# A change to a kernel

A Trainium2 kernel in raw Bass. Each change is traced through the code before it is run; then its result is given, and at the end why.

## The inputs

From the reference program:

~~~python
D_MODEL = 1024
BATCH = 1
SEQ = 512
DEPTH = 1
HG_HEADS = 8
HG_DK = 128
HG_DV = D_MODEL // HG_HEADS
HG_KWIDTH = HG_HEADS * HG_DK
HG_VWIDTH = HG_HEADS * HG_DV
HG_CHUNK = 64
AT_Q_HEADS = 16
AT_KV_HEADS = 4
AT_HEAD_DIM = D_MODEL // AT_Q_HEADS
AT_GROUP = AT_Q_HEADS // AT_KV_HEADS
WINDOW = 128
AT_BLOCK = WINDOW
AT_QWIDTH = AT_Q_HEADS * AT_HEAD_DIM
AT_KVWIDTH = AT_KV_HEADS * AT_HEAD_DIM
N_EXPERTS = 32
TOP_K = 4
D_FF_EXPERT = D_MODEL
SWIGLU_LIMIT = 7.0
SWIGLU_ALPHA = 1.702
MOE_BLOCK = 128
NORM_EPS = 1e-5
IN_SIZES = (HG_KWIDTH, HG_KWIDTH, HG_KWIDTH, HG_VWIDTH, HG_VWIDTH, AT_QWIDTH, AT_KVWIDTH, AT_KVWIDTH, D_MODEL, D_MODEL)
IN_WIDTH = sum(IN_SIZES)
IN_SPLITS = tuple(int(c) for c in np.cumsum(IN_SIZES)[:-1])
kernel_name = 'hybrid_hgrn2_swa_moe_encoder_block'
_drawn_inputs = setup_inputs
def setup_inputs(seed: int = 0) -> dict:
    key = jax.random.key(seed)
    ks = jax.random.split(key, 16)
    f32 = jnp.float32
    def nrm(k, shape, scale):
        return scale * jax.random.normal(k, shape, f32)
    x = jax.random.normal(ks[0], (BATCH, SEQ, D_MODEL), f32)
    norm_mix_gain = 1.0 + nrm(ks[1], (DEPTH, D_MODEL), 0.01)
    w_in = nrm(ks[2], (DEPTH, D_MODEL, IN_WIDTH), D_MODEL ** -0.5)
    hg_lb_fwd = nrm(ks[3], (DEPTH + 1, HG_KWIDTH), 0.1)
    hg_lb_bwd = nrm(ks[4], (DEPTH + 1, HG_KWIDTH), 0.1)
    hg_norm_gain = 1.0 + nrm(ks[5], (DEPTH, HG_DV), 0.01)
    attn_sink = nrm(ks[6], (DEPTH, AT_Q_HEADS), 0.5)
    w_out = nrm(ks[7], (DEPTH, D_MODEL, D_MODEL), D_MODEL ** -0.5)
    norm_ffn_gain = 1.0 + nrm(ks[8], (DEPTH, D_MODEL), 0.01)
    w_router = nrm(ks[9], (DEPTH, D_MODEL, N_EXPERTS), D_MODEL ** -0.5)
    b_router = nrm(ks[10], (DEPTH, N_EXPERTS), 0.01)
    w_up_gate = nrm(ks[11], (DEPTH, N_EXPERTS, D_MODEL, 2 * D_FF_EXPERT), D_MODEL ** -0.5)
    b_up_gate = nrm(ks[12], (DEPTH, N_EXPERTS, 2 * D_FF_EXPERT), 0.01)
    w_down = nrm(ks[13], (DEPTH, N_EXPERTS, D_FF_EXPERT, D_MODEL), D_FF_EXPERT ** -0.5)
    b_down = nrm(ks[14], (DEPTH, N_EXPERTS, D_MODEL), 0.01)
    final_norm_gain = 1.0 + nrm(ks[15], (D_MODEL,), 0.01)
    return {'x': x, 'norm_mix_gain': norm_mix_gain, 'w_in': w_in, 'hg_lb_fwd': hg_lb_fwd,
            'hg_lb_bwd': hg_lb_bwd, 'hg_norm_gain': hg_norm_gain, 'attn_sink': attn_sink,
            'w_out': w_out, 'norm_ffn_gain': norm_ffn_gain, 'w_router': w_router,
            'b_router': b_router, 'w_up_gate': w_up_gate, 'b_up_gate': b_up_gate,
            'w_down': w_down, 'b_down': b_down, 'final_norm_gain': final_norm_gain}
def setup_inputs(seed=0):
    import zlib
    import numpy as np
    out = dict(_drawn_inputs(seed))
    spreads = {}
    factors = {'hg_lb_fwd': 3.345,
     'hg_lb_bwd': 3.364,
     'hg_norm_gain': 2.938,
     'b_up_gate': 8.0,
     'b_down': 8.0,
     'final_norm_gain': 5.719}
    for name, (base, spread) in spreads.items():
        noise = np.random.default_rng([zlib.crc32(name.encode()), seed]).standard_normal(out[name].shape)
        drawn = base * np.exp(spread * noise) if base else spread * noise
        out[name] = __import__('jax').numpy.asarray(drawn.astype(out[name].dtype))
    for name, factor in factors.items():
        out[name] = (out[name] * factor).astype(out[name].dtype)
    return out
~~~

## The kernel

This version passes the check below. Parts that the changes do not touch are left out, as marked.

~~~python
from contextlib import ExitStack
import numpy as np
import concourse.bass as bass
from concourse import mybir
F32, F32R, BF16 = mybir.dt.float32, mybir.dt.float32r, mybir.dt.bfloat16
I32, U32 = mybir.dt.int32, mybir.dt.uint32
ALU, ACT, AX = mybir.AluOpType, mybir.ActivationFunctionType, mybir.AxisListType
P = 128
T, D = 512, 1024
NT, KD = T // P, D // P
NH = 8
CH = 64
NCH = T // CH
QH, KVH, DH = 16, 4, 64
# ... lines 15 to 20 stand in the diff
MAXOVER = T * TOPK // BLK - 1
LIMIT, ALPHA = 7.0, 1.702
# ... lines 23 to 25 left out
C_Q, C_FF, C_FB, C_V, C_G = 0, D, 2 * D, 3 * D, 4 * D
C_AQ = 5 * D
# ... lines 28 to 59 left out
def build(nc, x, norm_mix_gain, w_in, hg_lb_fwd, hg_lb_bwd, hg_norm_gain, attn_sink, w_out,
# ... lines 61 to 69 left out
    def sb(name, shape, dt=F32):
        size = int(np.prod(shape[1:])) * (2 if dt == BF16 else 4)
        t = nc.alloc_sbuf_tensor_at(name, shape, dt, offset=at[0])
        at[0] += -(-size // 32) * 32
        return t
# ... lines 75 to 123 left out
    assert at[0] <= 229368, at[0]
    at[0] = front_work
# ... lines 126 to 137 stand in the diff
    hres = sb("hres", [P, NT, D])
    bias = sb("bias", [3 * NE, 3 * D], BF16)
    tab = sb("tab", [P, NE * NB, 2], I32)
# ... lines 141 to 145 left out
    done = sb("done", [P, 1])
# ... lines 147 to 179 left out
    xTH = sb("xTH", [P, KD, P], F32R)
    xTL = sb("xTL", [P, KD, P], F32R)
    gcl = sb("gcl", [P, FF]); ucl = sb("ucl", [P, FF]); sg = sb("sg", [P, FF]); actv = sb("actv", [P, FF])
    aTH = sb("aTH", [P, KD, P], F32R)
    aTL = sb("aTL", [P, KD, P], F32R)
# ... lines 185 to 194 left out
    bank = [nc_psum[:, i * 512:(i + 1) * 512] for i in range(8)]
    def sem(name):
        return nc.alloc_semaphore(name)
    def sems(name, n):
        return [sem(f"{name}{i}") for i in range(n)]
    ident = cst[:, K_ID:K_TF]
    gain_mix = [vecs[:, R_NG + k:R_NG + k + 1] for k in range(KD)]
    def mm3(ps, lh, ll, rh, rl, start, stop):
        nc.tensor.matmul(ps, lh, rh, start=start, stop=False)
        nc.tensor.matmul(ps, lh, rl, start=False, stop=False)
# ... lines 205 to 211 stand in the diff
    vecT_done, vec_ready, lb_step, lb_exp = sem("vecT_done"), sem("vec_ready"), sem("lb_step"), sem("lb_exp")
    zeroed = sem("zeroed")
    w_hi, w_lo, proj_done = sem("w_hi"), sem("w_lo"), sem("proj_done")
    kd_ready, av_ready = sem("kd_ready"), sem("av_ready")
    th_ready, f_ready, k_ready, ln_ready, cum_ready = sem("th_ready"), sem("f_ready"), sem("k_ready"), sem("ln_ready"), sem("cum_ready")
    q_ready, ec_ready, dc_ready, qk_ready = sem("q_ready"), sem("ec_ready"), sem("dc_ready"), sem("qk_ready")
    kT_done, kt_ready, sc_done, sc_ready = sem("kT_done"), sem("kt_ready"), sem("sc_done"), sem("sc_ready")
    U_done, st_ready, o_done = sem("U_done"), sem("st_ready"), sem("o_done")
    tht_ready, v_ready, ts_free, G1_step, G1_ready, vab_ready = sem("tht_ready"), sem("v_ready"), sem("ts_free"), sem("G1_step"), sem("G1_ready"), sem("vab_ready")
    osq_ready, oms_step, osd_ready, ors_ready, og_ready, mg_ready = sem("osq_ready"), sem("oms_step"), sem("osd_ready"), sem("ors_ready"), sem("og_ready"), sem("mg_ready")
    aq_ready, kcur_ready, vcur_ready = sem("aq_ready"), sem("kcur_ready"), sem("vcur_ready")
    s_done, s_ready, mx_ready, nm_ready, p_ready = sem("s_done"), sem("s_ready"), sem("mx_ready"), sem("nm_ready"), sem("p_ready")
    pT_done, pT_ready, att_done = sem("pT_done"), sem("pT_ready"), sem("att_done")
    se_ready, l_step, att_step, ma_ready = sem("se_ready"), sem("l_step"), sem("att_step"), sem("ma_ready")
    mT_done, mh_done, ml_done = sem("mT_done"), sem("mh_done"), sem("ml_done")
    wo_done, h_in, h_ready = sem("wo_done"), sem("h_in"), sem("h_ready")
    sq1, ms1, sd1, rs1, xr_ready, x2_out = sem("sq1"), sem("ms1"), sem("sd1"), sem("rs1"), sem("xr_ready"), sems("x2_out", 2)
    b_in, b_step = sem("b_in"), sem("b_step")
# ... lines 230 to 237 stand in the diff
    g_ready, ucl_ready, sg_ready, t_ready, act_ready = sem("g_ready"), sem("ucl_ready"), sem("sg_ready"), sem("t_ready"), sem("act_ready")
    aT_done, aTh_ready, aTl_ready = sem("aT_done"), sem("aTh_ready"), sem("aTl_ready")
    y_ready, y_out, experts_done = sem("y_ready"), sem("y_out"), sem("experts_done")
    yk_in, acc_step, sq2, ms2, sd2, rs2, fin_ready, out_done = sems("yk_in", 2), sem("acc_step"), sem("sq2"), sem("ms2"), sem("sd2"), sem("rs2"), sem("fin_ready"), sems("out_done", 2)
    nsink_ready, pay_ready, ixs_ready = sem("nsink_ready"), sem("pay_ready"), sem("ixs_ready")
    fg_in, ng_in = sem("fg_in"), sem("ng_in")
# ... lines 244 to 251 left out
    def at_head(fn, eng, first=True):
        fn(0, True, False)
# ... lines 254 to 268 stand in the diff
            eng.wait_ge(over_out, 16)
        n = eng.value_load(regs_in[0:1, 0:1], min_val=0, max_val=MAXOVER)
        with eng.If(n > 0):
            with eng.Fori(0, MAXOVER) as j:
                with eng.If(n > j):
                    if needs_code:
                        code = eng.value_load(over_list[bass.ds(j, 1), 0:1], min_val=0, max_val=NE * NB - 1)
# ... lines 276 to 280 left out
    with nc.Block() as block:
        @block.sync
        def _(sp):
# ... lines 284 to 292 left out
            def load_block(slot, col, free):
                src = w_in_t[:, :, bass.ds(col, P)] if not isinstance(col, int) else w_in_t[:, :, col:col + P]
# ... lines 295 to 297 left out
                sp.dma_start(fraw[:, slot, :, :], src).then_inc(fraw_in[slot], 16)
# ... lines 299 to 302 left out
            with sp.Fori(1, NH) as h:
                for b in range(8):
                    col = sp.snap(h * P + block_cols[b])
                    load_block(b % 4, col, sp.to_reg(8 * h + (PRE_B + b - 3)))
# ... lines 307 to 330 stand in the diff
            for r in range(3):
                sp.dma_start(braw[r * NE:(r + 1) * NE, 0:2 * FF], b_up_gate[0]).then_inc(b_in, 16)
# ... lines 333 to 342 stand in the diff
            sp.wait_ge(rT_done, NT * 2)
            sp.dma_start(wr[:, :, :], w_router[0].rearrange("(k p) n -> p k n", p=P)).then_inc(wr_in, 16)
            sp.dma_start(brb[:, :], b_router.to_broadcast([P, NE])).then_inc(wr_in, 16)
            sp.wait_ge(fill_ready, 1)
            sp.dma_start(slots.rearrange("(p c) t -> p (c t)", p=P), fill[:, :]).then_inc(fill_out, 16)
            sp.wait_ge(slot_out, 16 * NT * TOPK)
# ... lines 349 to 378 stand in the diff
                if j >= 2:
# ... lines 380 to 391 left out
        def _(pe):
# ... lines 393 to 396 left out
            for k in range(KD):
                for j in range(NT):
                    if k == 0:
                        pe.wait_ge(xn0, j + 1)
                    last = nc.tensor.transpose(bank[k][:, j * P:(j + 1) * P], xt[:, j, k * P:(k + 1) * P], ident)
                last.then_inc(xt_done, 1)
            def project_cols(g, slot, split, ready, bank_sem, bank_n):
# ... lines 404 to 406 left out
                for k in range(KD):
                    last = mm3(bank[g % 2], wsH[:, slot, k, :], wsL[:, slot, k, :], xnH[:, k, :], xnL[:, k, :],
                               k == 0, k == KD - 1)
                last.then_inc(proj_done, 1)
            def project_tokens(g, j, nblk, ready, bank_sem, bank_n):
# ... lines 412 to 415 left out
                for k in range(KD):
                    last = mm3(ps, xnH[:, k, tok], xnL[:, k, tok], tsH[:, k, 0:nblk, :], tsL[:, k, 0:nblk, :],
# ... lines 418 to 426 left out
            def updates(h):
                pe.wait_ge(vab_ready, 2 * h + 2)
                for d, (kt, U) in enumerate(((ktF, U4), (ktB, U6))):
# ... lines 430 to 436 left out
                    for j in range(NT):
                        last = nc.tensor.matmul(U[:, 2 * j:2 * j + 2, :], kt[:, j, :], vab[:, j, :, :],
# ... lines 439 to 469 left out
            def attend(h, us):
                for u in us:
# ... lines 472 to 479 left out
                    for i in range(len(tiles)):
                        last = nc.tensor.transpose(bank[2 + a][:, i * P:(i + 1) * P], sbuf_p[:, a, i * P:(i + 1) * P], ident)
                    last.then_inc(pT_done, 1)
                for u in us:
# ... lines 484 to 490 left out
                    for i, t in enumerate(tiles):
                        last = nc.tensor.matmul(bank[7][:, n * P + a * DH:n * P + (a + 1) * DH], pTs[:, a, i, :],
                                                vcur[:, t, :], start=i == 0, stop=i == len(tiles) - 1)
                    last.then_inc(att_done, 1)
            def keys_and_chunk_scores(h, d):
# ... lines 496 to 501 left out
                for j in range(NT):
                    last = nc.tensor.transpose(bank[2][:, j * P:(j + 1) * P], ki[:, j * P:(j + 1) * P], ident)
# ... lines 504 to 506 left out
                for j in range(NT):
                    tok = slice(j * P, (j + 1) * P)
                    last = nc.tensor.matmul(bank[3][:, tok], ki[:, tok], qd[:, tok], start=True, stop=True)
# ... lines 510 to 535 left out
                keys_and_chunk_scores(h, 1)
# ... lines 537 to 542 stand in the diff
                    pe.wait_ge(ml_done, k - 5)
                elif k == 0:
                    pe.wait_ge(mg_ready, NH)
                for j in range(NT):
                    last = nc.tensor.transpose(bank[b_][:, j * P:(j + 1) * P], merged[:, j, k * P:(k + 1) * P], ident)
# ... lines 548 to 562 stand in the diff
                    b_ = 2 * (j % 2) + half
# ... lines 564 to 567 left out
                    for k in range(4 * half, 4 * half + 4):
                        last = nc.tensor.transpose(bank[b_][:, (k % 4) * P:(k % 4 + 1) * P], xr[:, j % 2, k * P:(k + 1) * P], ident)
                    last.then_inc(rT_done, 1)
            pe.wait_ge(rT_ready, 2 * NT)
            pe.wait_ge(wr_in, 32)
            for j in range(NT):
                for k in range(KD):
                    last = nc.tensor.matmul(bank[4][:, j * NE:(j + 1) * NE], rT[:, k, j * P:(j + 1) * P], wr[:, k, :],
# ... lines 576 to 578 left out
            for j in range(NT + 1):
                tiles = list(range(min(j, NT)))
                ps = bank[5][:, j * NE:(j + 1) * NE]
                for n_, t in enumerate(tiles):
                    last = nc.tensor.matmul(ps, cst[:, K_ON:K_ON + P], msk[:, t, :], start=n_ == 0,
                                            stop=j == NT and n_ == NT - 1)
                if j < NT:
                    last = nc.tensor.matmul(ps, cst[:, K_LT:K_LT + P], msk[:, j, :], start=not tiles, stop=True)
            last.then_inc(pos_done, 1)
            def x_part(i):
                pe.wait_ge(xg_in, 16 * i + 16)
                if first(i):
                    pe.wait_ge(xg_zero, 1)
                for b_ in range(2):
# ... lines 593 to 599 stand in the diff
                if first(i):
                    pe.wait_ge(b_step, BIAS_STEPS)
                for n in range(4):
# ... lines 603 to 613 stand in the diff
                for b_ in range(2):
# ... lines 615 to 621 stand in the diff
                for n in range(2):
# ... lines 623 to 636 stand in the diff
            a_part(0, 4)
            with pe.Fori(1, NE - 1) as i:
                up_part(i)
                pe.wait_ge(aTl_ready, 2 * i)
                x_part(i + 1)
                down_part(i - 1)
                a_part(i, 2 * i + 4)
            up_part(NE - 1)
            down_part(NE - 2)
            a_part(NE - 1, 2 * NE)
            down_part(NE - 1)
# ... lines 648 to 656 stand in the diff
            A = nc.scalar.activation
            for j in range(NT):
# ... lines 659 to 661 left out
                A(junk[:, :], xt[:, j, :], ACT.Square, accum_out=stat[:, j:j + 1]).then_inc(sq0, 1)
            for j in range(NT):
                act.wait_ge(ms0, j + 1)
                A(stat[:, 8 + j:9 + j], stat[:, 4 + j:5 + j], ACT.Sqrt).then_inc(sd0, 1)
# ... lines 666 to 735 left out
            def head(h, is_first, is_last):
# ... lines 737 to 789 left out
                A(att[:, 32:40], att[:, 24:32], ACT.Exp).then_inc(se_ready, 1)
# ... lines 791 to 793 left out
                evac_kT(h, 1)
# ... lines 795 to 820 stand in the diff
                    act.wait_ge(x2_out[j % 2], 16)
                    act.wait_ge(rT_done, 2 * (j - 2) + 2)
                A(xr[:, j % 2, :], hres[:, j, :], ACT.Square, accum_out=stat[:, 16 + j:17 + j]).then_inc(sq1, 1)
                act.wait_ge(ms1, j + 1)
                A(stat[:, 24 + j:25 + j], stat[:, 20 + j:21 + j], ACT.Sqrt).then_inc(sd1, 1)
            for j in range(NT):
                for half in range(2):
                    n = 2 * j + half
                    act.wait_ge(rT_done, n + 1)
                    A(rT[:, 4 * half:4 * half + 4, j * P:(j + 1) * P],
                      bank[2 * (j % 2) + half].rearrange("p (k t) -> p k t", k=4), ACT.Copy).then_inc(rT_ready, 1)
# ... lines 832 to 897 stand in the diff
                if j >= 2:
                    act.wait_ge(out_done[j % 2], 16)
                A(fin[:, j % 2, :], acc[:, j % 2, :], ACT.Square, accum_out=stat[:, 32 + j:33 + j]).then_inc(sq2, 1)
                act.wait_ge(ms2, j + 1)
                A(stat[:, 40 + j:41 + j], stat[:, 36 + j:37 + j], ACT.Sqrt).then_inc(sd2, 1)
        @block.vector
        def _(dve):
# ... lines 905 to 959 left out
            def states(h, d):
                U, S, dc = ((nc_psum[:, 4 * 512:6 * 512], SF, dcF), (nc_psum[:, 6 * 512:8 * 512], SB, dcB))[d]
                U = U.rearrange("p (n v) -> p n v", n=NCH)
# ... lines 963 to 1118 left out
            at_head(head, dve)
            states(NH - 1, 0)
# ... lines 1121 to 1142 stand in the diff
                    V.tensor_tensor(hs, hs, bank[2 * j + n], ALU.add).then_inc(h_ready, 1)
            for j in range(NT):
                dve.wait_ge(sq1, j + 1)
                V.tensor_scalar(stat[:, 20 + j:21 + j], stat[:, 16 + j:17 + j], 1.0 / D, EPS, ALU.mult, ALU.add).then_inc(ms1, 1)
# ... lines 1147 to 1207 left out
            def x_low(i):
                for b_ in range(2):
                    dve.wait_ge(xTh_ready, 2 * i + b_ + 1)
                    V.tensor_tensor(xTL[:, 4 * b_:4 * b_ + 4, :], bank[6 + b_].rearrange("p (k s) -> p k s", k=4),
                                    xTH[:, 4 * b_:4 * b_ + 4, :].bitcast(F32), ALU.subtract).then_inc(xTl_ready, 1)
            def a_low(i):
                for b_ in range(2):
# ... lines 1215 to 1222 stand in the diff
                V.tensor_scalar(ucl[:, :], hu[:, FF:2 * FF], LIMIT, -LIMIT, ALU.min, ALU.max).then_inc(ucl_ready, 1)
            def swiglu(i):
# ... lines 1225 to 1229 left out
                dve.wait_ge(sg_ready, i + 1)
                if not first(i):
# ... lines 1232 to 1274 stand in the diff
                    dve.wait_ge(fin_ready, j - 1)
                dve.wait_ge(yk_in[j % 2], 64 * (j // 2 + 1))
# ... lines 1277 to 1282 left out
                V.tensor_scalar(stat[:, 36 + j:37 + j], stat[:, 32 + j:33 + j], 1.0 / D, EPS, ALU.mult, ALU.add).then_inc(ms2, 1)
# ... lines 1284 to 1290 left out
        def _(gp):
            G = nc.gpsimd
# ... lines 1293 to 1297 left out
            for kv in range(KVH):
                src, dst = (slice(0, DH), slice(DH, P)) if kv % 2 == 0 else (slice(DH, P), slice(0, DH))
# ... lines 1300 to 1311 left out
            def kv_of(h):
# ... lines 1313 to 1315 left out
                src = kdup[:, kv, :] if isinstance(h, int) else kdup[:, bass.ds(kv, 1), :].rearrange("p o t -> p (o t)")
# ... lines 1317 to 1320 left out
            def head(h, is_first, is_last):
# ... lines 1322 to 1331 left out
                G.tensor_copy(vab[0:CH, :, 0, :], vv[0:CH, :, :]).then_inc(vab_ready, 1)
                gp.wait_ge(zeroed, 3)
                gp.wait_ge(vab_ready, 2 * h + 1)
                G.tensor_copy(vab[CH:P, :, 1, :], vv[CH:P, :, :]).then_inc(vab_ready, 1)
# ... lines 1336 to 1338 left out
            gp.wait_ge(zeroed, 3)
# ... lines 1340 to 1345 stand in the diff
                ins.then_inc(b_step, 1)
                step[0] += 1
                gp.wait_ge(b_step, step[0])
            for part in range(3):
                own = slice(part * NE, (part + 1) * NE)
                chain(G.tensor_copy(bias[own, :], braw[own, :]))
                for later in range(part + 1, 3):
                    own2 = slice(later * NE, (later + 1) * NE)
# ... lines 1354 to 1359 stand in the diff
                pv = pay[:, :, :].rearrange("p (j k) c -> p j k c", k=TOPK)
                G.iota(pv[:, :, k, 0], pattern=[[P, NT]], base=0, channel_multiplier=1).then_inc(pay_ready, 1)
                G.iota(pv[:, :, k, 1], pattern=[[P, NT]], base=k * T, channel_multiplier=1).then_inc(pay_ready, 1)
# ... lines 1363 to 1377 left out
            def gather(i, code):
                if not first(i):
                    gp.wait_ge(xT_done, 2 * i)
                src = tab[:, code, :] if isinstance(code, int) else tab[:, bass.ds(code, 1), :].rearrange("p o c -> p (o c)")
                G.tensor_copy(ixg[:, :], src).then_inc(ix_ready, 1)
                n = i + 1 if isinstance(i, int) else gp.to_reg(i + 1)
                gp.wait_ge(x2_out[0], 32)
                gp.wait_ge(ix_ready, n)
                gp.indirect_dma_start(xg[:, :], None, x2d, bass.IndirectOffsetOnAxis(ap=ixg[:, 0:1], axis=0),
# ... lines 1387 to 1423 stand in the diff
        'norm_ffn_gain', 'w_router', 'b_router', 'w_up_gate', 'b_up_gate', 'w_down', 'b_down', 'final_norm_gain']
# ... lines 1425 to 1437 left out
~~~

## The check

Each version is built for the chip and then run in the instruction-level simulator with its race detector on. The run must end, and the outputs must be finite and agree with the reference within bounds. A version can fail by a data race, a semaphore race, a deadlock, NaN or inf, wrong values, a read of memory that it has not written, or a refusal by the build. The simulator fills memory that was never written with NaN and refuses most reads of bytes that still belong to an earlier tile.

## Change 1, to the kernel above

~~~diff
--- before.py
+++ after.py
@@ -15,6 +15,8 @@
 WIN = 128
 NE, TOPK, FF = 32, 4, 1024
 RS_MAX = 1 + NT + NT + 2
+RAW, SPLIT = 6, 4
+BODY = 12
 BIAS_STEPS = 9
 BLK = 128
 NB = T // BLK
@@ -126,12 +128,9 @@
     xt = sb("xt", [P, NT, D])
     junk = sb("junk", [P, D])
     at[0] = small_top
-    uraw = sb("uraw", [P, 4, 2 * FF])
-    draw = sb("draw", [P, 2, 2, D])
-    uH = sb("uH", [P, 2, 2 * FF], F32R)
-    uL = sb("uL", [P, 2, 2 * FF], F32R)
-    dH = sb("dH", [P, 2, 2, D], F32R)
-    dL = sb("dL", [P, 2, 2, D], F32R)
+    wraw = sb("wraw", [P, RAW, 2 * FF])
+    wH = sb("wH", [P, SPLIT, 2 * FF], F32R)
+    wL = sb("wL", [P, SPLIT, 2 * FF], F32R)
     moe_w_top = at[0]
     at[0] = max(moe_w_top, front_w_top)
     at[0] = max(at[0], front_work)
@@ -205,7 +204,7 @@
         return nc.tensor.matmul(ps, ll, rh, start=False, stop=stop)
     cst_in, vec_in, bc_in = sem("cst_in"), sem("vec_in"), sem("bc_in")
     x_in = sems("x_in", NT)
-    fraw_in, uraw_in, draw_in = sems("fraw_in", 4), sems("uraw_in", 4), sems("draw_in", 2)
+    fraw_in, wraw_in = sems("fraw_in", 4), sems("wraw_in", RAW)
     kdup_in = sem("kdup_in")
     sq0, ms0, sd0, rs0, xn0 = sem("sq0"), sem("ms0"), sem("sd0"), sem("rs0"), sem("xn0")
     xt_done, xh_done, xl_done = sem("xt_done"), sem("xh_done"), sem("xl_done")
@@ -230,8 +229,7 @@
     rT_done, rT_ready, wr_in, lg_done, r_step, rexp_ready = sem("rT_done"), sem("rT_ready"), sem("wr_in"), sem("lg_done"), sem("r_step"), sem("rexp_ready")
     mask_ready, pos_done, row_ready, fill_ready, fill_out, slot_out = sem("mask_ready"), sem("pos_done"), sem("row_ready"), sem("fill_ready"), sem("fill_out"), sem("slot_out")
     tab_in, over_ready, over_out = sem("tab_in"), sem("over_ready"), sem("over_out")
-    u_hi, u_lo, u_lop, u_used = sem("u_hi"), sem("u_lo"), sem("u_lop"), sem("u_used")
-    d_hi, d_lo, d_used = sem("d_hi"), sem("d_lo"), sem("d_used")
+    p_hi, p_lo, p_lop, p_used = sem("p_hi"), sem("p_lo"), sem("p_lop"), sem("p_used")
     sel_in = sems("sel_in", 2)
     ix_ready, xg_in, xg_zero = sem("ix_ready"), sem("xg_in"), sem("xg_zero")
     xT_done, xTh_ready, xTl_ready = sem("xT_done"), sem("xTh_ready"), sem("xTl_ready")
@@ -254,15 +252,30 @@
         with eng.Fori(1, NH - 1) as h:
             fn(h, False, False)
         fn(NH - 1, False, True)
-    POOL_P = (2, 5)
-    VEC_P = tuple(p for p in range(8) if p not in POOL_P)
+    POOL_B = (1, 5, 9)
+    VEC_B = tuple(b for b in range(BODY) if b not in POOL_B)
     def first(i):
         return isinstance(i, int) and i == 0
-    def wait_u_split(eng, i, p):
-        if p in POOL_P:
-            eng.wait_ge(u_lop, len(POOL_P) * i + (POOL_P.index(p) + 1))
+    def wait_split(eng, k, b):
+        if b in POOL_B:
+            eng.wait_ge(p_lop, len(POOL_B) * k + (POOL_B.index(b) + 1))
         else:
-            eng.wait_ge(u_lo, len(VEC_P) * i + (VEC_P.index(p) + 1))
+            eng.wait_ge(p_lo, len(VEC_B) * k + (VEC_B.index(b) + 1))
+    def high(act, k, b):
+        act.wait_ge(wraw_in[b % RAW], 16 * BODY // RAW * k + 16 * (b // RAW + 1))
+        if not (first(k) and b < SPLIT):
+            act.wait_ge(p_used, BODY * k + (b + 1 - SPLIT))
+        nc.scalar.activation(wH[:, b % SPLIT, :], wraw[:, b % RAW, :], ACT.Copy).then_inc(p_hi, 1)
+    def low_part(eng, engine, k, b, done):
+        eng.wait_ge(p_hi, BODY * k + (b + 1))
+        engine.tensor_tensor(wL[:, b % SPLIT, :], wraw[:, b % RAW, :], wH[:, b % SPLIT, :].bitcast(F32),
+                             ALU.subtract).then_inc(done, 1)
+    def up_at(i, over=False):
+        return (i, 4) if over or first(i) else (i, 0)
+    def down_at(i, over=False):
+        return (i + 1, 0) if over or (isinstance(i, int) and i == NE - 1) else (i + 1, 8)
+    def used(at_, n):
+        return BODY * at_[0] + (at_[1] + n)
     def run_overflow(eng, item, needs_code=False):
         eng.wait_ge(over_ready, 1)
         if needs_code:
@@ -307,24 +320,21 @@
             sp.wait_ge(w_lo, PRE_B + 8 * NH)
             sp.wait_ge(proj_done, PRE_G + 8 * NH)
             d_src0 = w_out.rearrange("(q k p) n -> q p k n", p=P, k=2)
-            def load_d(slot, src, free):
-                if free is not None:
-                    sp.wait_ge(d_lo, free)
-                sp.dma_start(draw[:, slot, :, :], src).then_inc(draw_in[slot], 16)
-            def load_u(p, src, i):
-                if p >= 4:
-                    wait_u_split(sp, i, p - 4)
-                elif not first(i):
-                    wait_u_split(sp, i - 1, p + 4)
-                sp.dma_start(uraw[:, p % 4, :], src).then_inc(uraw_in[p % 4], 16)
+            def load_piece(k, b, src):
+                if b >= RAW:
+                    wait_split(sp, k, b - RAW)
+                elif not first(k):
+                    wait_split(sp, k - 1, b + BODY - RAW)
+                sp.dma_start(wraw[:, b % RAW, :] if len(src.shape) == 2 else
+                             wraw[:, b % RAW, :].rearrange("p (k n) -> p k n", k=2), src).then_inc(wraw_in[b % RAW], 16)
             def up_src(e, p):
                 return w_up_gate[0][bass.ds(e, 1), p * P:(p + 1) * P, :].rearrange("o p n -> (o p) n")
             def down_src(e, q):
                 return w_down[0][bass.ds(e, 1), q * 2 * P:(q + 1) * 2 * P, :].rearrange("o (k p) n -> p (o k) n", p=P)
-            load_d(0, d_src0[0], None)
-            load_d(1, d_src0[1], None)
-            for p in range(4):
-                load_u(p, up_src(0, p), 0)
+            for q in range(4):
+                load_piece(0, q, d_src0[q])
+            for p in range(2):
+                load_piece(0, 4 + p, up_src(0, p))
             sp.wait_ge(mg_ready, NH)
             for j in range(NT):
                 sp.dma_start(hres[:, j, :], x[0, j * P:(j + 1) * P, :]).then_inc(h_in, 16)
@@ -333,10 +343,8 @@
                 sp.dma_start(braw[r * NE:(r + 1) * NE, 2 * FF:], b_down[0]).then_inc(b_in, 16)
             sp.dma_start(fgain[:, :], final_norm_gain.rearrange("(a n) -> a n", a=1).to_broadcast([P, D])).then_inc(fg_in, 16)
             sp.dma_start(ngain[:, :], norm_ffn_gain.to_broadcast([P, D])).then_inc(ng_in, 16)
-            load_d(0, d_src0[2], 1)
-            load_d(1, d_src0[3], 2)
-            for p in range(4, 6):
-                load_u(p, up_src(0, p), 0)
+            for p in range(2, 6):
+                load_piece(0, 4 + p, up_src(0, p))
             for j in range(NT):
                 sp.wait_ge(xr_ready, j + 1)
                 sp.dma_start(x2d[j * P:(j + 1) * P, :], xr[:, j % 2, :]).then_inc(x2_out[j % 2], 16)
@@ -349,30 +357,35 @@
             sp.dma_start(tab[:, :, :], slots.rearrange("(p c) t -> p c t", p=P)).then_inc(tab_in, 16)
             sp.wait_ge(over_ready, 1)
             sp.dma_start(over_list[:, :], ovi[:, 0:1]).then_inc(over_out, 16)
-            def load_sel(s, e, used, n):
+            def load_sel(s, e, used):
                 row = selectors[bass.ds(e, 1), :, :].rearrange("o p n -> (o p) n")
-                if n is not None:
-                    sp.wait_ge(used, n)
+                if used is not None:
+                    sp.wait_ge(p_used, used)
                 sp.dma_start(sel[:, s, :].bitcast(mybir.dt.uint16), row).then_inc(sel_in[s], 16)
-            def load_down(i, e):
-                load_sel(1, e, d_used, None if first(i) else 4 * i + 1)
+            def load_body(e, is_first):
+                load_sel(0, e, 5 if is_first else BODY * e - (BODY - 1))
+                for p in range(8):
+                    load_piece(e, p, up_src(e, p))
+                load_sel(1, e - 1, None if is_first else BODY * e - 3)
                 for q in range(4):
-                    load_d(q % 2, down_src(e, q), 4 * i + (4 + q - 1))
-            def load_up(i, e):
-                load_sel(0, e, u_used, None if first(i) else 8 * i - 7)
-                for p in range(8):
-                    load_u(p, up_src(e, p), i)
-            load_sel(0, 0, None, None)
+                    load_piece(e, 8 + q, down_src(e - 1, q))
+            load_sel(0, 0, None)
             for p in range(6, 8):
-                load_u(p, up_src(0, p), 0)
-            with sp.Fori(1, NE) as e:
-                load_up(e, e)
-                load_down(e - 1, e - 1)
-            load_down(NE - 1, NE - 1)
+                load_piece(0, 4 + p, up_src(0, p))
+            load_body(1, True)
+            with sp.Fori(2, NE) as e:
+                load_body(e, False)
+            load_sel(1, NE - 1, BODY * NE - 3)
+            for q in range(4):
+                load_piece(NE, q, down_src(NE - 1, q))
             def overflow(i, code):
                 e = nc.s_assert_within(code >> 2, 0, NE - 1, skip_runtime_bounds_check_because="codes are below NE * NB")
-                load_up(i, e)
-                load_down(i, e)
+                load_sel(0, e, BODY * i - 7)
+                for p in range(8):
+                    load_piece(i, 4 + p, up_src(e, p))
+                load_sel(1, e, BODY * i + 1)
+                for q in range(4):
+                    load_piece(i + 1, q, down_src(e, q))
             run_overflow(sp, overflow, needs_code=True)
             sp.wait_ge(experts_done, 1)
             for j in range(NT):
@@ -537,6 +550,8 @@
             at_head(head, pe)
             updates(NH - 1)
             output(NH - 1)
+            def half_piece(kk, n):
+                return slice(kk * D + n * 512, kk * D + (n + 1) * 512)
             for k in range(KD):
                 b_ = k % 6
                 if k >= 6:
@@ -548,15 +563,15 @@
                 last.then_inc(mT_done, 1)
             pe.wait_ge(ml_done, KD)
             for q in range(4):
-                pe.wait_ge(d_lo, q + 1)
+                wait_split(pe, 0, q)
                 for kk in range(2):
                     k = 2 * q + kk
                     for j in range(NT):
                         for n in range(2):
                             last = mm3(bank[2 * j + n], mTH[:, k, j * P:(j + 1) * P], mTL[:, k, j * P:(j + 1) * P],
-                                       dH[:, q % 2, kk, n * 512:(n + 1) * 512], dL[:, q % 2, kk, n * 512:(n + 1) * 512],
+                                       wH[:, q, half_piece(kk, n)], wL[:, q, half_piece(kk, n)],
                                        k == 0, k == KD - 1)
-                last.then_inc(d_used, 1)
+                last.then_inc(p_used, 1)
             for j in range(NT):
                 pe.wait_ge(xr_ready, j + 1)
                 for half in range(2):
@@ -593,7 +608,8 @@
                     for k in range(4 * b_, 4 * b_ + 4):
                         last = nc.tensor.transpose(bank[6 + b_][:, (k % 4) * P:(k % 4 + 1) * P], xg[:, k * P:(k + 1) * P], ident)
                     last.then_inc(xT_done, 1)
-            def up_part(i):
+            def up_part(i, over=False):
+                k, b0 = up_at(i, over)
                 if not first(i):
                     pe.wait_ge(ucl_ready, i)
                 pe.wait_ge(sel_in[0], 16 * i + 16)
@@ -603,11 +619,12 @@
                     nc.tensor.matmul(bank[n], sel[:, 0, :], bias[:, n * 512:(n + 1) * 512], start=True, stop=False)
                 pe.wait_ge(xTl_ready, 2 * i + 2)
                 for p in range(8):
-                    wait_u_split(pe, i, p)
+                    wait_split(pe, k, b0 + p)
+                    slot = (b0 + p) % SPLIT
                     for n in range(4):
                         cols = slice(n * 512, (n + 1) * 512)
-                        last = mm3(bank[n], xTH[:, p, :], xTL[:, p, :], uH[:, p % 2, cols], uL[:, p % 2, cols], False, p == 7)
-                    last.then_inc(u_used, 1)
+                        last = mm3(bank[n], xTH[:, p, :], xTL[:, p, :], wH[:, slot, cols], wL[:, slot, cols], False, p == 7)
+                    last.then_inc(p_used, 1)
             def a_part(i, x_before):
                 pe.wait_ge(act_ready, i + 1)
                 pe.wait_ge(xTl_ready, x_before)
@@ -615,7 +632,8 @@
                     for k in range(4 * b_, 4 * b_ + 4):
                         last = nc.tensor.transpose(bank[6 + b_][:, (k % 4) * P:(k % 4 + 1) * P], actv[:, k * P:(k + 1) * P], ident)
                     last.then_inc(aT_done, 1)
-            def down_part(i):
+            def down_part(i, over=False):
+                k, b0 = down_at(i, over)
                 if not first(i):
                     pe.wait_ge(y_ready, i)
                 pe.wait_ge(sel_in[1], 16 * i + 16)
@@ -623,14 +641,13 @@
                     nc.tensor.matmul(bank[4 + n], sel[:, 1, :], bias[:, (4 + n) * 512:(5 + n) * 512], start=True, stop=False)
                 pe.wait_ge(aTl_ready, 2 * i + 2)
                 for q in range(4):
-                    pe.wait_ge(d_lo, 4 * i + (4 + q + 1))
+                    wait_split(pe, k, b0 + q)
+                    slot = (b0 + q) % SPLIT
                     for kk in range(2):
-                        k = 2 * q + kk
                         for n in range(2):
-                            cols = slice(n * 512, (n + 1) * 512)
-                            last = mm3(bank[4 + n], aTH[:, k, :], aTL[:, k, :], dH[:, q % 2, kk, cols], dL[:, q % 2, kk, cols],
-                                       False, k == KD - 1)
-                    last.then_inc(d_used, 1)
+                            last = mm3(bank[4 + n], aTH[:, 2 * q + kk, :], aTL[:, 2 * q + kk, :], wH[:, slot, half_piece(kk, n)],
+                                       wL[:, slot, half_piece(kk, n)], False, 2 * q + kk == KD - 1)
+                    last.then_inc(p_used, 1)
             x_part(0)
             up_part(0)
             x_part(1)
@@ -648,9 +665,9 @@
             def overflow(i):
                 pe.wait_ge(aTl_ready, 2 * i)
                 x_part(i)
-                up_part(i)
+                up_part(i, True)
                 a_part(i, 2 * i + 2)
-                down_part(i)
+                down_part(i, True)
             run_overflow(pe, overflow)
         @block.scalar
         def _(act):
@@ -795,26 +812,13 @@
             at_head(head, act)
             norm_square(NH - 1)
             norm_sqrt(NH - 1)
+            for q in range(4):
+                high(act, 0, q)
             for k in range(KD):
                 act.wait_ge(mT_done, k + 1)
                 A(mTH[:, k, :], bank[k % 6], ACT.Copy).then_inc(mh_done, 1)
-            act.wait_ge(mT_done, KD)
-            for q in range(4):
-                act.wait_ge(draw_in[q % 2], 16 * (q // 2) + 16)
-                if q >= 2:
-                    act.wait_ge(d_used, q - 1)
-                A(dH[:, q % 2, :, :], draw[:, q % 2, :, :], ACT.Copy).then_inc(d_hi, 1)
-            def split_u(i, p):
-                act.wait_ge(uraw_in[p % 4], 32 * i + 16 * (p // 4 + 1))
-                if not (first(i) and p < 2):
-                    act.wait_ge(u_used, 8 * i + (p - 1))
-                A(uH[:, p % 2, :], uraw[:, p % 4, :], ACT.Copy).then_inc(u_hi, 1)
-            def split_d(i, q):
-                act.wait_ge(draw_in[q % 2], 32 * i + 16 * (q // 2 + 3))
-                act.wait_ge(d_used, 4 * i + (4 + q - 1))
-                A(dH[:, q % 2, :, :], draw[:, q % 2, :, :], ACT.Copy).then_inc(d_hi, 1)
-            split_u(0, 0)
-            split_u(0, 1)
+            for p in range(3):
+                high(act, 0, 4 + p)
             for j in range(NT):
                 act.wait_ge(h_ready, 2 * j + 2)
                 if j >= 2:
@@ -832,66 +836,63 @@
             act.wait_ge(r_step, RS_MAX)
             for j in range(NT):
                 A(gst[:, j, 0:4], v8[:, j, 0:4], ACT.Exp, bias=gst[:, j, 4:5], accum_out=gst[:, j, 5:6]).then_inc(rexp_ready, 1)
-            def x_high(i):
+            def x_high(i, last_up):
                 for b_ in range(2):
                     act.wait_ge(xT_done, 2 * i + b_ + 1)
-                    if b_ == 0 and not first(i):
-                        act.wait_ge(u_used, 8 * i)
+                    if b_ == 0 and last_up is not None:
+                        act.wait_ge(p_used, last_up)
                     A(xTH[:, 4 * b_:4 * b_ + 4, :], bank[6 + b_].rearrange("p (k s) -> p k s", k=4), ACT.Copy).then_inc(xTh_ready, 1)
-            def a_high(i):
+            def a_high(i, last_down):
                 for b_ in range(2):
                     act.wait_ge(aT_done, 2 * i + b_ + 1)
-                    if b_ == 0 and not first(i):
-                        act.wait_ge(d_used, 4 * i + 4)
+                    if b_ == 0 and last_down is not None:
+                        act.wait_ge(p_used, last_down)
                     A(aTH[:, 4 * b_:4 * b_ + 4, :], bank[6 + b_].rearrange("p (k s) -> p k s", k=4), ACT.Copy).then_inc(aTh_ready, 1)
             def sigmoid(i):
                 act.wait_ge(g_ready, i + 1)
                 if not first(i):
                     act.wait_ge(act_ready, i)
                 A(sg[:, :], gcl[:, :], ACT.Sigmoid, scale=ALPHA).then_inc(sg_ready, 1)
-            def y_evac(i):
-                act.wait_ge(d_used, 4 * i + 8)
+            def y_evac(i, over=False):
+                act.wait_ge(p_used, used(down_at(i, over), 4))
                 if not first(i):
                     act.wait_ge(y_out, 16 * i)
                 A(ysb[:, :], ybank, ACT.Copy).then_inc(y_ready, 1)
-            x_high(0)
-            for p in range(2, 8):
-                split_u(0, p)
-            x_high(1)
+            x_high(0, None)
+            for p in range(3, 8):
+                high(act, 0, 4 + p)
+            high(act, 1, 0)
+            x_high(1, used(up_at(0), 8))
             sigmoid(0)
-            split_u(1, 0)
-            split_u(1, 1)
-            a_high(0)
-            def main(i, prefetch):
-                for p in range(2, 8):
-                    split_u(i, p)
-                split_d(i - 1, 0)
-                split_d(i - 1, 1)
+            high(act, 1, 1)
+            high(act, 1, 2)
+            a_high(0, None)
+            def body(i, prefetch):
+                for b in range(3, 11):
+                    high(act, i, b)
+                high(act, i, 11)
                 if prefetch:
-                    x_high(i + 1)
+                    x_high(i + 1, used((i, 0), 8))
                 sigmoid(i)
-                split_d(i - 1, 2)
-                split_d(i - 1, 3)
-                if prefetch:
-                    split_u(i + 1, 0)
-                    split_u(i + 1, 1)
+                for b in range(3 if prefetch else 1):
+                    high(act, i + 1, b)
                 y_evac(i - 1)
-                a_high(i)
+                a_high(i, used((i, 8), 4))
             with act.Fori(1, NE - 1) as i:
-                main(i, True)
-            main(NE - 1, False)
-            for q in range(4):
-                split_d(NE - 1, q)
+                body(i, True)
+            body(NE - 1, False)
+            for q in range(1, 4):
+                high(act, NE, q)
             y_evac(NE - 1)
             def overflow(i):
-                x_high(i)
+                x_high(i, used((i, 0), 0))
                 for p in range(8):
-                    split_u(i, p)
+                    high(act, i, 4 + p)
                 sigmoid(i)
-                a_high(i)
+                a_high(i, used((i, 0), 4))
                 for q in range(4):
-                    split_d(i, q)
-                y_evac(i)
+                    high(act, i + 1, q)
+                y_evac(i, True)
             run_overflow(act, overflow)
             for j in range(NT):
                 act.wait_ge(acc_step, 4 * j + 4)
@@ -1121,22 +1122,18 @@
             states(NH - 1, 1)
             norm_stats(NH - 1)
             gated_output(NH - 1)
+            def low_piece(k, b):
+                low_part(dve, V, k, b, p_lo)
+            low_piece(0, 0)
             for k in range(KD):
                 dve.wait_ge(mh_done, k + 1)
                 V.tensor_tensor(mTL[:, k, :], bank[k % 6], mTH[:, k, :].bitcast(F32), ALU.subtract).then_inc(ml_done, 1)
-            for q in range(4):
-                dve.wait_ge(d_hi, q + 1)
-                V.tensor_tensor(dL[:, q % 2, :, :], draw[:, q % 2, :, :], dH[:, q % 2, :, :].bitcast(F32), ALU.subtract).then_inc(d_lo, 1)
-            def low_u(i, p):
-                dve.wait_ge(u_hi, 8 * i + (p + 1))
-                V.tensor_tensor(uL[:, p % 2, :], uraw[:, p % 4, :], uH[:, p % 2, :].bitcast(F32), ALU.subtract).then_inc(u_lo, 1)
-            def low_d(i, q):
-                dve.wait_ge(d_hi, 4 * i + (4 + q + 1))
-                V.tensor_tensor(dL[:, q % 2, :, :], draw[:, q % 2, :, :], dH[:, q % 2, :, :].bitcast(F32), ALU.subtract).then_inc(d_lo, 1)
-            low_u(0, 0)
-            low_u(0, 1)
+            low_piece(0, 2)
+            low_piece(0, 3)
+            for b in (4, 6):
+                low_piece(0, b)
             dve.wait_ge(h_in, 16 * NT)
-            dve.wait_ge(d_used, 4)
+            dve.wait_ge(p_used, 4)
             for j in range(NT):
                 for n in range(2):
                     hs = hres[:, j, n * 512:(n + 1) * 512]
@@ -1215,8 +1212,8 @@
                     dve.wait_ge(aTh_ready, 2 * i + b_ + 1)
                     V.tensor_tensor(aTL[:, 4 * b_:4 * b_ + 4, :], bank[6 + b_].rearrange("p (k s) -> p k s", k=4),
                                     aTH[:, 4 * b_:4 * b_ + 4, :].bitcast(F32), ALU.subtract).then_inc(aTl_ready, 1)
-            def clamp(i):
-                dve.wait_ge(u_used, 8 * i + 8)
+            def clamp(i, over=False):
+                dve.wait_ge(p_used, used(up_at(i, over), 8))
                 if not first(i):
                     dve.wait_ge(act_ready, i)
                 V.tensor_scalar(gcl[:, :], hu[:, 0:FF], LIMIT, None, ALU.min).then_inc(g_ready, 1)
@@ -1232,43 +1229,40 @@
                     dve.wait_ge(aT_done, 2 * i)
                 V.tensor_tensor(actv[:, :], ucl[:, :], sg[:, :], ALU.mult).then_inc(act_ready, 1)
             x_low(0)
-            for p in VEC_P[2:]:
-                low_u(0, p)
+            for b in (7, 8, 10, 11):
+                low_piece(0, b)
+            low_piece(1, 0)
             clamp(0)
             x_low(1)
             swiglu(0)
-            low_u(1, 0)
-            low_u(1, 1)
+            low_piece(1, 2)
             a_low(0)
-            def main(i, prefetch):
-                for p in VEC_P[2:]:
-                    low_u(i, p)
-                low_d(i - 1, 0)
-                low_d(i - 1, 1)
+            def body(i, prefetch):
+                for b in (3, 4, 6, 7, 8, 10):
+                    low_piece(i, b)
                 clamp(i)
+                low_piece(i, 11)
                 if prefetch:
                     x_low(i + 1)
                 swiglu(i)
-                low_d(i - 1, 2)
-                low_d(i - 1, 3)
+                low_piece(i + 1, 0)
                 if prefetch:
-                    low_u(i + 1, 0)
-                    low_u(i + 1, 1)
+                    low_piece(i + 1, 2)
                 a_low(i)
             with dve.Fori(1, NE - 1) as i:
-                main(i, True)
-            main(NE - 1, False)
-            for q in range(4):
-                low_d(NE - 1, q)
+                body(i, True)
+            body(NE - 1, False)
+            for q in (2, 3):
+                low_piece(NE, q)
             def overflow(i):
                 x_low(i)
-                for p in VEC_P:
-                    low_u(i, p)
-                clamp(i)
+                for b in (4, 6, 7, 8, 10, 11):
+                    low_piece(i, b)
+                clamp(i, True)
                 swiglu(i)
                 a_low(i)
-                for q in range(4):
-                    low_d(i, q)
+                for q in (0, 2, 3):
+                    low_piece(i + 1, q)
             run_overflow(dve, overflow)
             for j in range(NT):
                 if j >= 2:
@@ -1340,6 +1334,9 @@
             gp.wait_ge(lb_step, 10)
             kv_of(0)
             at_head(head, gp)
+            def low_piece(k, b):
+                low_part(gp, G, k, b, p_lop)
+            low_piece(0, 1)
             gp.wait_ge(b_in, 16 * 6)
             step = [0]
             def chain(ins):
@@ -1354,6 +1351,7 @@
                     chain(G.tensor_copy(bias[own2, :], braw[own2, :]))
                     chain(G.tensor_tensor(braw[own2, :], braw[own2, :], bias[own2, :], ALU.subtract))
             assert step[0] == BIAS_STEPS
+            low_piece(0, 5)
             gp.wait_ge(rT_done, 2 * NT)
             G.memset(fill[:, :], NONE).then_inc(fill_ready, 1)
             for k in range(TOPK):
@@ -1387,37 +1385,44 @@
                                       bounds_check=last_token, oob_is_err=False).then_inc(xg_in, 16)
             def scatter(i, code):
                 src = tab[:, code, :] if isinstance(code, int) else tab[:, bass.ds(code, 1), :].rearrange("p o c -> p (o c)")
+                n, last = (i + 1, 16 * i) if isinstance(i, int) else (gp.to_reg(i + 1), gp.to_reg(16 * i))
                 gp.wait_ge(tab_in, 16)
-                gp.wait_ge(y_ready, i + 1)
+                gp.wait_ge(y_ready, n)
+                if not first(i):
+                    gp.wait_ge(y_out, last)
                 G.tensor_copy(ixs[:, :], src).then_inc(ixs_ready, 1)
                 gp.wait_ge(tab_in, 16)
                 gp.wait_ge(ixs_ready, i + 1)
                 gp.indirect_dma_start(yd, bass.IndirectOffsetOnAxis(ap=ixs[:, 1:2], axis=0), ysb[:, :], None,
                                       bounds_check=last_assignment, oob_is_err=False).then_inc(y_out, 16)
-                gp.wait_ge(y_out, 16 * i + 16)
-            def low_u(i, p):
-                gp.wait_ge(u_hi, 8 * i + (p + 1))
-                G.tensor_tensor(uL[:, p % 2, :], uraw[:, p % 4, :], uH[:, p % 2, :].bitcast(F32), ALU.subtract).then_inc(u_lop, 1)
             gather(0, 0)
-            for p in POOL_P:
-                low_u(0, p)
+            low_piece(0, 9)
             gather(1, NB)
-            def main(i, prefetch):
-                for p in POOL_P:
-                    low_u(i, p)
+            def body(i, prefetch, is_second):
+                low_piece(i, 1)
                 if prefetch:
                     gather(i + 1, NB * (i + 1))
-                scatter(i - 1, NB * (i - 1))
-            with gp.Fori(1, NE - 1) as i:
-                main(i, True)
-            main(NE - 1, False)
+                if not is_second:
+                    scatter(i - 2, NB * (i - 2))
+                low_piece(i, 5)
+                low_piece(i, 9)
+            body(1, True, True)
+            body(2, True, False)
+            with gp.Fori(3, NE - 1) as i:
+                body(i, True, False)
+            body(NE - 1, False, False)
+            low_piece(NE, 1)
+            scatter(NE - 2, NB * (NE - 2))
             scatter(NE - 1, NB * (NE - 1))
+            gp.wait_ge(y_out, 16 * NE)
             def overflow(i, code):
                 code = gp.snap(code)
                 gather(i, code)
-                for p in POOL_P:
-                    low_u(i, p)
+                low_piece(i, 5)
+                low_piece(i, 9)
+                low_piece(i + 1, 1)
                 scatter(i, code)
+                gp.wait_ge(y_out, 16 * i + 16)
             run_overflow(gp, overflow, needs_code=True)
             G.memset(done[:, :], 0.0).then_inc(experts_done, 1)
 _INS = ['x', 'norm_mix_gain', 'w_in', 'hg_lb_fwd', 'hg_lb_bwd', 'hg_norm_gain', 'attn_sink', 'w_out',
~~~

### Trace

1. The diff in order.
- Constants RAW 6, SPLIT 4, BODY 12.
- Buffers `uraw`, `draw`, `uH`, `uL`, `dH`, `dL` become `wraw`, `wH`, `wL`.
- Semaphores `wraw_in[6]`, `p_hi`, `p_lo`, `p_lop`, `p_used` replace thirteen.
- Helpers `wait_split`, `high`, `low_part`, `up_at`, `down_at`, `used` are new.
- SP: `load_piece`, `load_body`, new `load_sel` thresholds.
- PE: w_out, up and down read the ring.
- ScalarE: `high(act, 0, q)` moves before the mT evacuation; `body` is reordered.
- VectorE: low pieces are redistributed, 9 of 12.
- GpSimd: pieces 1, 5, 9; the scatter lags one body more and waits differently.

2. Space. Before: 4·8 + 2·8 + four times 16 KiB = 112 KiB. After: 6·8 + 4·8 + 4·8 = 112 KiB. `moe_w_top` does not move, so no later address moves. Semaphores fall from 13 to 10.

3. Piece numbering. Body 0 holds w_out at b 0..3 and up(0) at 4..11. Body k holds up(k) at 0..7 and down(k-1) at 8..11. Body NE holds down(NE-1) at 0..3, then overflow up at 4..11. Twelve divides by 6 and 4, so slots continue across bodies. PE order is w_out, `up_part(0)`, then `up_part(i)`, `down_part(i-1)`, and finally `down_part(NE-1)`. `p_used` therefore counts pieces exactly in order: 4, 12, 20, 24, and so on.

4. Does `high` overwrite a live `wH` slot? It waits `BODY * k + (b + 1 - SPLIT)`. For (0,4) that is 1, w_out piece 0 used. For (1,0) it is 9, piece (0,8) used. For (5,11) it is 68 = 60+8, piece (5,7) used. Each is the slot's previous tenant. `low_part` waits `p_hi` for the same piece, so `wL` inherits that order.

5. Raw arrivals: `16 * BODY // RAW * k` is 32k, with two loads per slot per body; (1,0) waits 48, its slot's third load. `load_piece` waits for the split of the piece six earlier: (0,6) on (0,0), (1,0) on (0,6), (NE,0) on (NE-1,6), overflow (NE,4) on (NE-1,10). The low split follows the high split, so both readers have finished. One load per slot is in flight, so the partial increments of two DMAs that the Trainium skill's DMA page warns about cannot mix.

6. Do the low counters match issue order? VEC_B is (0,2,3,4,6,7,8,10,11). VectorE runs body 0 as 0; 2,3; 4,6; 7,8,10,11. Body 1 runs 0, 2, then 3,4,6,7,8,10, then 11, then (2,0),(2,2). The end runs (NE,0), then 2,3; overflow adds 4,6,7,8,10,11 and the next body's 0,2,3. GpSimd runs 1,5,9 per body, then (NE,1), and overflow 5,9,(i+1,1). Both give full counts in order.

7. Startup cycle? ScalarE does highs 0..3 with no `p_used` wait, then mT. VectorE does (0,0), mTL, then 2,3. GpSimd does (0,1) before `b_in`. PE uses w_out 0..3. Highs 4..6 need `p_used` 1..3. SP pieces 6..9 need splits 0..3 only and precede the `xr_ready` waits. VectorE's 4 and 6 need uses up to 3, which come before its own wait for 4. Nothing circular.

8. Was the removed `act.wait_ge(mT_done, KD)` a guard? The preceding loop had already waited up to KD, but `high` now also runs before that loop. `wH` and `wL` lie over front memory from `small_top`; `high` waits `wraw_in`, whose DMAs follow `w_lo` and `proj_done` at their final counts. ScalarE's last norm step also follows the last head. Still unfinished are `gated_output(NH - 1)` and the merged transposes. The layout of their buffers is in left-out lines 75 to 123; the allocator does place work buffers from `front_work`, with later data above the maximum of `moe_w_top`, `front_w_top` and `front_work`. No printed line shows an overlap, so this remains a residual risk.

9. First expert. `high(0,8)` needs 5: PE has used (0,4), after x_low(0). `high(1,0)` needs 9. `clamp(0)` waits 12. `x_high(1, 12)` protects `xTH`. Then sigmoid, (1,1), (1,2) need 10 and 11. PE reaches `x_part(1)` after gather(1), which GpSimd issues after (0,9). `high(0,9)` waits only for use 6. Closed.

10. Middle body i=5. ScalarE's (5,11) needs 68, end of up. VectorE's (5,10) needs `p_hi` 71, hence use 67, before `clamp` at 68. After sigmoid, `high(6,0)` needs 69, first down piece. PE's `down_part(4)` needs y_ready 4 from `y_evac(3)` in body 4, and splits 8..11, all issued earlier. `y_evac(4)` waits 72 and y_out 64. The latter is scatter(3), run in GpSimd body 5 before (5,5); scatter(3) itself needs y_ready 4. So the later scatter forms no cycle with the pieces.

11. Can `ixs` or `ysb` be overwritten during a scatter? `scatter(i)` waits y_out `16 * i` before rewriting `ixs`, and `y_evac(i)` waits the same count before rewriting `ysb`. Only one scatter is in flight. Body 1 skips it, body 2 does scatter(0), the loop from 3 does scatter(1) onward, body 31 does scatter(29), then 30 and 31 follow. `gp.wait_ge(y_out, 16 * NE)` closes the main part.

12. Last bodies. Body 31 without prefetch issues high (32,0) only, then `y_evac(30)` at 384 with y_out 480 from scatter(29). Highs (32,1..3) need 382..384. GpSimd's (32,1) precedes scatter(30), whose y_ready 31 exists. `y_evac(31)` needs 388 and y_out 496 from scatter(30). This terminates.

13. Selectors: slot 0 reload for e waits 12e-11, the first up use of body e-1; for e=1 it waits 5. Slot 1 waits 12e-3, the first down use. Overflow's 12i-7 is 377 at i=32 and exact at 33 (389 = 384+5); 12i+1 is also exact. The bias matmul precedes that use, and the skill's TensorE page states that matmuls complete in program order.

14. Overflow: `x_high` waits 12i, `a_high` 12i+4, and `up_at`/`down_at` give (i,4) and (i+1,0), consistent with the PE order. The w_out and down matmul slices `kk * D + n * 512` match the `k=2` load layout. GpSimd touches SBUF only.

15. Counts, slots and orders agree at both ends. The riskiest new access is the early `wH`/`wL` writing over front memory, closed as far as printed by the `w_lo` and `proj_done` waits behind `wraw_in`. The forecast is a pass, with a data race there as the alternative.

Verdict before the run: it passes the check (chance of passing: 77 in 100).

### Result

The version passed the check.

## Why change 1 passed

A near version deadlocked:

~~~text
DeadlockException: Deadlock detected!
simulate(): machine quiescent with 33 timeline(s) still parked — deadlock:
  core 0 I-2042: parked on SemWait { wait: SyncWait { sync_type: semaphore, id: 181, ant_name: Some("ml_done"), wait_mode: sem_ge_imm, wait_value: Some(1), wait_reg: None }, receive_overhead_ns: 29 }
  core 0 I-308: parked on SemWait { wait: SyncWait { sync_type: semaphore, id: 210, ant_name: Some("p_lo"), wait_mode: sem_ge_imm, wait_value: Some(2), wait_reg: None }, receive_overhead_ns: 0 }
[cut]
~~~

From that version to this one:

~~~diff
--- before.py
+++ after.py
@@ -1126,9 +1126,8 @@
                 low_part(dve, V, k, b, p_lo)
             low_piece(0, 0)
-            dve.wait_ge(mT_done, KD)
-            low_piece(0, 2)
             for k in range(KD):
                 dve.wait_ge(mh_done, k + 1)
                 V.tensor_tensor(mTL[:, k, :], bank[k % 6], mTH[:, k, :].bitcast(F32), ALU.subtract).then_inc(ml_done, 1)
+            low_piece(0, 2)
             low_piece(0, 3)
             for b in (4, 6):
~~~

The place that could most easily break is the bank ring of the merged transposes. PE uses `b_ = k % 6` for `KD` = 8 groups of `NT` = 4 transposes, with one `mT_done` per group, and at k = 6 waits `pe.wait_ge(ml_done, k - 5)`, which is `ml_done` 1. Only VectorE's mTL loop supplies that, so VectorE must enter it before all eight groups exist. Here it issues `low_piece(0, 0)`, then the loop gated per k by `dve.wait_ge(mh_done, k + 1)`. The low piece depends on ScalarE's `high(act, 0, q)`, which comes before ScalarE's mT evacuation and has no `p_used` wait for b below 4, so it does not wait on PE's transposes.

The near version put `dve.wait_ge(mT_done, KD)` before the loop. PE gives `mT_done` 6 and parks on `ml_done` 1, the message's I-2042; VectorE needs 8 and never raises `ml_done`. `low_piece(0, 2)` stood after that wait, so `p_lo` stays at 1. I-308, waiting for `p_lo` 2, is likely SP's `load_piece` for b = 8, which `wait_split` ties to piece 2. The moved piece by itself would be satisfiable, by the code. The rule comes from the code: six banks, eight groups of transposes, release only by the consumer.

The trace in hindsight. The forecast was right. Step 7 decided it: it gave VectorE's order as "(0,0), mTL, then 2,3" and found "Nothing circular". It did not write down PE's `ml_done` wait at k = 6, the link on which the near version stopped, so the main startup risk was closed only in part. The recounted thresholds agree: 48 for (1,0), 68 for (5,11), 72 and 64 for `y_evac(4)`, 384 and 480 for `y_evac(30)`, 388 and 496 for `y_evac(31)`, 377 and 389 in overflow. Step 8 rested on left-out layout lines; the result settles its doubt about early `wH` and `wL` writes in the simulator only, and a run on a chip is not run.

To carry over. When work or a wait is placed ahead of a loop that frees a ring of PSUM banks, compare the count it waits for with the number of banks the producer can fill before it needs the first release: a wait for 8 in front of a 6-bank ring cannot be met.
